# A change to a kernel

A Trainium2 kernel in raw Bass. Each change is traced through the code before it is run; then its result is given, and at the end why.

## The inputs

From the reference program:

~~~python
D_MODEL = 1024
BATCH = 1
SEQ = 256
DEPTH = 1
CHUNK = 64
EPS = 1e-6
D_CONV = D_MODEL
CONV_K = 31
SSM_EXPAND = 2
D_INNER = SSM_EXPAND * D_MODEL
SSM_HEADDIM = 64
SSM_HEADS = D_INNER // SSM_HEADDIM
SSM_GROUPS = 4
SSM_HPG = SSM_HEADS // SSM_GROUPS
SSM_STATE = 128
SSM_CONV_K = 4
N_BRANCHES = 2
IN_GLU = 2 * D_CONV
IN_Z = D_INNER
IN_XBC = D_INNER + 2 * SSM_GROUPS * SSM_STATE
IN_DT = SSM_HEADS
IN_GATE = N_BRANCHES * D_MODEL
D_IN_PROJ = IN_GLU + IN_Z + IN_XBC + IN_DT + IN_GATE
MOE_GROUPS = 8
MOE_EXPERTS_PER_GROUP = 8
N_EXPERTS = MOE_GROUPS * MOE_EXPERTS_PER_GROUP
MOE_TOP_K = 2
D_FF_EXPERT = D_MODEL // 2
MOE_BLOCK = 128
DEPTH_2 = 2
MLA_HEADS = 8
MLA_NOPE = 64
MLA_ROPE = 32
MLA_QK = MLA_NOPE + MLA_ROPE
MLA_V = 64
MLA_Q_RANK = 384
MLA_KV_RANK = 256
ROPE_BASE = 10000.0
Q_BLOCK = 128
GLA_HEADS = 4
GLA_DK = 64
GLA_DV = 128
GLA_GATE_RANK = 16
GLA_TAU = 16.0
GLA_CHUNK = 64
S5_CH = 512
S5_GROUP = 16
S5_GROUPS = S5_CH // S5_GROUP
S5_STATE = 64
def setup_inputs(seed=0):
    out = dict(first_inputs(seed))
    for name, value in second_inputs(seed + 1).items():
        if name != "x":
            out[name + "_2"] = value
    return out
def setup_inputs(seed=0):
    import zlib
    import numpy as np
    out = dict(_drawn_inputs(seed))
    spreads = {}
    factors = {'norm1_g': 7.474,
     'cv_dw_b': 8.0,
     'cv_ln_g': 8.0,
     'cv_ln_b': 8.0,
     'ssm_conv_b': 8.0,
     'd_skip': 99.575,
     'ssm_norm_g': 8.0,
     'b_grp': 8.0,
     'b_er': 7.026,
     'norm1_g_2': 2.864,
     'mla_q_norm_g_2': 8.0,
     'mla_kv_norm_g_2': 8.0,
     'mla_q_head_g_2': 8.0,
     'mla_k_head_g_2': 8.0,
     'gla_b_gate_2': 2.951,
     'gla_out_g_2': 5.898,
     's5_lam_re_2': 64.0,
     's5_lam_im_2': 16.573,
     's5_b_re_2': 31.744,
     's5_b_im_2': 31.768,
     's5_c_re_2': 32.36,
     's5_c_im_2': 32.544,
     's5_log_dt_2': 21.202,
     's5_b_glu_2': 58.622,
     'gate_b_2': 8.0,
     'norm2_g_2': 4.143}
    for name, (base, spread) in spreads.items():
        noise = np.random.default_rng([zlib.crc32(name.encode()), seed]).standard_normal(out[name].shape)
        drawn = base * np.exp(spread * noise) if base else spread * noise
        out[name] = jnp.asarray(drawn.astype(out[name].dtype))
    for name, factor in factors.items():
        out[name] = (out[name] * factor).astype(out[name].dtype)
    return out
~~~

## The kernel

This version passes the check below. Parts that the changes do not touch are left out, as marked.

~~~python
from contextlib import ExitStack
import numpy as np
import concourse.bass as bass
from concourse import mybir
F32 = mybir.dt.float32
I32 = mybir.dt.int32
U32 = mybir.dt.uint32
F32R = mybir.dt.float32r
ALU = mybir.AluOpType
ACT = mybir.ActivationFunctionType
AX = mybir.AxisListType
D = 1024
T = 256
# ... lines 14 to 33 left out
CONST = [("ident", 128), ("ones", 128), ("amask", 128), ("lmask", 128), ("before", 128), ("iota", 256), ("upto", 64),
# ... lines 35 to 37 left out
    at, out = 0, {}
# ... lines 39 to 42 left out
AFTER = {
    "mm_branch": ("ada_columns", 12), "mm_gate": ("ada_rows", 12), "mm_glu": ("cb", 4), "mm_in": ("cs_row", 32), "mm_inner": ("dt_turned", 1),
    "mm_intra": ("mean_sum", 1), "mm_ket": ("mixed", 32), "mm_kv": ("mm_a", 8), "mm_o": ("mm_b", 8), "mm_out": ("mm_dt", 1), "mm_outer": ("mm_f", 32),
    "mm_pt": ("mm_x", 24), "mm_q": ("x_turned", 8),
    "angle": ("ada_row", 12), "eb": ("exp", 32), "exped": ("ln1p", 1), "gate_ln": ("n1", 8), "gelu": ("silu_c", 1), "glu": ("sg", 8),
    "groot": ("uc_high", 8), "gsq": ("xa", 24), "head_root": ("xt", 24), "mg_high": ("yc_high", 8), "n_high": ("z_high", 8), "hid_high": ("zg", 32),
    "at": ("centred", 8), "bc": ("col", 1), "branch": ("conv", 24), "demodulated": ("decay", 32), "fraction": ("dt", 1), "gate_in": ("gt", 4),
    "gqk": ("mod", 12), "h_mid": ("mu", 1), "h_out": ("n1_scaled", 8), "head_sum": ("pads", 2), "hid_low": ("rest", 1), "hid_sq": ("taps", 8),
    "inner": ("ut", 8), "ket": ("uc_low", 8), "latent": ("uc_unit", 8), "mg": ("weighed", 32), "mg_low": ("xdt", 8), "n_low": ("y", 16),
    "n_mid": ("yc", 8), "neg_max": ("yc_low", 8), "oa": ("yz", 16), "ob": ("z_low", 8), "oc": ("zn", 16), "outer": ("eps", 2),
# ... lines 53 to 56 left out
    def after(self, *results):
        for r in results:
            self.e.wait_ge(*r)
        if not results and self.last is not None:
            self.e.wait_ge(*self.last)
            self.last = None
        return self.e
    def done(self, ins, sem=None):
        sem = self.sem if sem is None else sem
        n = self.count[sem.name] = self.count.get(sem.name, 0) + 1
        ins.then_inc(sem, 1)
        self.last = (sem, n)
        return self.last
class Ring:
    def __init__(self, e, banks, named, emptied):
        self.e, self.banks, self.open, self.named, self.emptied = e, list(banks), set(), named, emptied
    def take(self, name):
        b = next(b for b in self.banks if b not in self.open)
        self.banks.remove(b)
        self.banks.append(b)
        self.open.add(b)
        self.named[name] = b
        if b in self.emptied:
            self.e.wait_ge(*self.emptied.pop(b))
        return b
    def until(self, b, sem, n):
        self.open.discard(b)
        self.emptied[b] = (sem, n)
class Kernel:
# ... lines 86 to 88 left out
        self.pb = [ctx.enter_context(nc.psum_tensor(f"pb{i}", [128, 512], F32)) for i in range(8)]
# ... lines 90 to 102 left out
            self.ring = first.enter_context(nc.sbuf_tensor("ring", [128, NSLOT, 4096], F32))
# ... lines 104 to 110 left out
        self.held, self.bank = {}, {}
    def sb(self, name, shape, dt=F32):
        return self.ctx.enter_context(self.nc.sbuf_tensor(name, shape, dt))
    def s(self, name):
        name = AFTER[name][0] if name in AFTER else name
        if name not in self.sems:
            self.sems[name] = self.ctx.enter_context(self.nc.semaphore(f"s_{name}"))
        return self.sems[name]
    def at(self, name, n):
        return self.s(name), AFTER[name][1] + n if name in AFTER else n
    def tiles(self, at, n):
# ... lines 122 to 134 left out
    def group(self, e, out, pairs):
        for i, (l, r) in enumerate(pairs):
            ins = e.matmul(out, l, r, start=(i == 0), stop=(i == len(pairs) - 1))
        return ins
# ... lines 139 to 144 left out
def square(k, o, x, g):
    if g >= 2:
        o.e.wait_ge(*k.at("squared_sum", g - 1))
    o.done(o.after().activation(k.tiles(85 + g % 2, 1)[:, 0, :], x, ACT.Square), k.s("square"))
def square_sum(k, e, g, r, first, last):
# ... lines 150 to 152 left out
    e.matmul(k.pb[SUMS][:, 0:T], k.con("ones"), k.tiles(85 + g % 2, 1)[:, 0, :], start=first, stop=last).then_inc(k.s("squared_sum"), 1)
def root(k, o, r, end, width):
# ... lines 155 to 157 left out
    o.done(o.after().activation(k.tiles(87, 1)[:, 0, :], k.pb[SUMS][:, 0:T], ACT.Sqrt, scale=1.0 / width, bias=k.eps), k.s("root"))
def inverse(k, o, r):
    o.e.wait_ge(*k.at("root", r + 1))
    o.done(o.after().reciprocal(k.tiles(88, 1)[:, 0, :], k.tiles(87, 1)[:, 0, :]), k.s("inverse"))
    return k.tiles(88, 1)[:, 0, :]
# ... lines 163 to 194 left out
def mixer_sp(k, e):
# ... lines 196 to 199 left out
    for n, (what, i) in enumerate(LOADS):
# ... lines 201 to 203 left out
        wide = 32 if what == "dt" else 512
        w = a["w_ada"] if what == "ada" else w_in
        e.dma_start(k.slot(n % 4, [128, 8, wide]), w_tile(w, 0, 8, c0, c0 + wide)).then_inc(k.s(f"slot{n % 4}"), 16)
    for n, (what, i) in enumerate(TAIL_LOADS):
# ... lines 208 to 217 left out
class Mix:
    def __init__(self, k):
        self.n1, self.uc, self.xa, self.z, self.g = k.tiles(0, 8), k.tiles(8, 8), k.tiles(16, 24), k.tiles(40, 16), k.tiles(56, 16)
        self.ut = k.flat(72, 8 * 286).rearrange("p (b n) -> p b n", b=8)
        self.xt = k.flat(81, 3 * 259).rearrange("p (b n) -> p b n", b=3)
        self.sg = k.tiles(52, 4)
        self.g1 = k.gain[:, 0:8]
        self.mr = k.scratch(17, 512)
        sm = k.tiles(89, 4)
# ... lines 227 to 234 left out
        self.yc, self.tmp = k.tiles(16, 8), k.tiles(82, 2)
# ... lines 236 to 239 left out
def ada_rows(k, e, ring, blk):
    w = mixer_slot(k, e, "ada", blk, [128, 8, 512])
    b = ring.take(("ada", blk))
# ... lines 243 to 248 left out
def ada_columns(k, e, ring, blk):
    b = ring.take(("mod", blk))
# ... lines 251 to 255 left out
def mixer_pe(k, e, emptied):
    m_ = Mix(k)
    n1, uc, xa, z = m_.n1, m_.uc, m_.xa, m_.z
    ring = Ring(e, [0, 1, 2, 3, 4, 5, 6], k.bank, emptied)
# ... lines 260 to 269 left out
    def product(name, w, c0, cols=128):
        b = ring.take(name)
        return b, k.group(e, k.pb[b][0:cols, 0:T], [(w[:, i, c0:c0 + cols], rhs[i]) for i in range(8)])
# ... lines 273 to 309 left out
    b = ring.take(("col", 0))
    e.wait_ge(*k.at("rest", 1))
    for i, x in enumerate((m_.dt[:, 0:128], m_.dt[:, 128:256], m_.cs[:, 0:128], m_.cs[:, 128:256], m_.rest)):
# ... lines 313 to 315 left out
    def prepare(grp):
        bm, cm = xa[:, 16 + grp, :], xa[:, 20 + grp, :]
        b = ring.take(("cb", grp))
# ... lines 319 to 323 left out
        for tt in range(2):
            b = ring.take(("xdt", 2 * grp + tt))
# ... lines 326 to 329 left out
    def decay(h):
        b = ring.take(("cs", h))
# ... lines 332 to 335 left out
    def mix(h):
        grp, hh = h // 8, h % 8
        lbuf, xd = m_.lb[h % 4], m_.xdt[grp % 2]
        if hh % 2 == 0:
            sums.append(ring.take(("y", h // 2)))
# ... lines 341 to 373 left out
    b = ring.take(("mean", 0))
    e.wait_ge(*k.at("taps", 8))
    k.group(e, k.pb[b][:, 0:T], [(k.con("ones"), uc[:, m, :]) for m in range(8)]).then_inc(k.s("mean_sum"), 1)
# ... lines 377 to 379 left out
    def halved_product(n, w, c0, x, kt, late):
        b = ring.take(("tail", n))
# ... lines 382 to 409 left out
def mixer_ac(k, e, o):
# ... lines 411 to 447 left out
    o.done(o.after().activation(m_.ex, m_.ex, ACT.Exp, scale=-1.0))
    o.done(o.after().activation(m_.ea, k.par("alog")[0:32, :], ACT.Exp))
    o.done(o.after().activation(m_.ex, m_.ex, ACT.Ln, bias=1.0), k.s("ln1p"))
    fills = [0]
    def filler():
# ... lines 453 to 457 left out
        acc = k.pb[k.bank["f", n]][:, 0:T]
        if n < 16:
            o.done(e.activation(z[:, n, :], acc, ACT.Silu), k.s("zg"))
        else:
            o.done(e.activation(g[:, n - 16, :], acc, ACT.Sigmoid), k.s("zg"))
# ... lines 463 to 469 left out
    for h in range(34):
        if h < 32:
            e.wait_ge(*k.at("decay", h + 1))
            o.done(e.activation(m_.lb[h % 4], m_.lb[h % 4], ACT.Exp), k.s("exp"))
# ... lines 474 to 515 left out
def tail_high(k, o, j):
    shape = tail_shape(j)
    slot, landed = tail_raw(j)
    raw, (low, high) = k.slot(slot, [128] + shape), halves(k, j, shape)
    o.e.wait_ge(*k.at(f"raw{slot}", landed))
# ... lines 521 to 538 left out
def mixer_ve(k, e, o):
# ... lines 540 to 623 left out
    def weigh(h):
        e.wait_ge(*k.at("exp", h + 1))
# ... lines 626 to 665 left out
    mu = k.tiles(88, 1)[:, 0, :]
# ... lines 667 to 683 left out
    for j in range(8):
# ... lines 685 to 688 left out
        for n in range(TAIL_GROUPS[j - 1] if j else 0, TAIL_GROUPS[j]):
            acc = k.pb[k.bank["tail", n]][:, 0:T]
            e.wait_ge(*k.at("mm_tail", n + 1))
            m = n % 8
            if n < 8:
                o.done(e.tensor_tensor(m_.yc[:, m, :], acc, g[:, 8 + m, :], ALU.mult), k.s("tail"))
            elif n < 16:
                t = o.done(e.tensor_tensor(m_.tmp[:, m % 2, :], acc, g[:, m, :], ALU.mult), k.s("tail"))
                o.done(o.after(t).tensor_tensor(m_.yc[:, m, :], m_.yc[:, m, :], m_.tmp[:, m % 2, :], ALU.add), k.s("yc"))
                if m:
                    yc_low(m - 1)
            else:
                o.done(e.scalar_tensor_tensor(k.h[:, m, :], acc, k.mod[:, 16 + m:17 + m], k.h[:, m, :], ALU.mult, ALU.add), k.s("tail"))
# ... lines 702 to 704 left out
class Moe:
    def __init__(self, k):
        self.n2 = k.tiles(0, 8)
        self.nt = k.flat(8, 2048).rearrange("p (t n) -> p t n", t=2)
        self.wr = k.flat(60, 576).rearrange("p (k n) -> p k n", n=72)
        self.at, self.f = 0, k.flat(64, 2048)
# ... lines 711 to 722 left out
        self.xg = [k.tiles(16 + 4 * i, 4).rearrange("p a b -> p (a b)").rearrange("p (k n) -> p k n", n=128) for i in range(2)]
# ... lines 724 to 755 left out
def moe_sp(k, e):
# ... lines 757 to 760 left out
    def quad(q):
# ... lines 762 to 765 left out
        for r, name in enumerate(("w1", "w3", "w2")):
# ... lines 767 to 778 left out
def moe_pe(k, e, emptied):
    v = Moe(k)
    emptied[SUMS] = k.at("root", ROOT["h"] + 1)
    ring = Ring(e, [0, 1, 2, SUMS], k.bank, emptied)
    ones = k.con("ones")
    e.wait_ge(*k.at("w_rt", 16))
    lg = [ring.take(("lg", tt)) for tt in range(2)]
# ... lines 786 to 792 left out
    for tt in range(2):
        for half in range(2):
            b = ring.take(("nt", 2 * tt + half))
# ... lines 796 to 799 left out
    for tt in range(2):
        b = ring.take(("place", tt))
        e.wait_ge(*k.at("asg", tt + 1))
        pairs = [(k.con("before"), v.asg[:, tt, :])] + [(ones, v.asg[:, 0, :])] * tt
        k.group(e, k.pb[b][:, 0:64], pairs).then_inc(k.s("place"), 1)
        ring.until(b, *k.at("pos", tt + 1))
    more = ring.take(("count", 0))
    k.group(e, k.pb[more][0:64, 0:1], [(v.asg[:, i, :], ones[:, 0:1]) for i in range(2)]).then_inc(k.s("counted"), 1)
    def count_more(step):
        p = k.pb[more]
        e.wait_ge(*k.at("blocks", step))
        if step == 1:
            k.group(e, p[0:64, 2:3], [(k.con("upto")[0:64, :], v.nb)]).then_inc(k.s("counted"), 1)
        else:
# ... lines 814 to 816 left out
            ring.until(more, *k.at("dst", 2))
# ... lines 818 to 831 left out
    def quad(q):
# ... lines 833 to 836 left out
        for half in range(2):
            b = ring.take(("xg", 2 * q + half))
            for m in range(4):
                kt = 4 * half + m
                ins = k.group(e, k.pb[b][:, 128 * m:128 * m + 128], [(v.nt[:, tt, kt:1024:8], v.sel[i][:, tt, :]) for tt in range(2)])
# ... lines 842 to 848 left out
        for r in range(2):
            b = ring.take(("h", 2 * q + r))
# ... lines 851 to 860 left out
            if r == 0:
                b = ring.take(("swt", q))
# ... lines 863 to 867 left out
        b = ring.take(("ht", q))
# ... lines 869 to 874 left out
        yb = [ring.take(("yb", 2 * q + c)) for c in range(2)]
# ... lines 876 to 899 left out
def moe_ac(k, e, o):
# ... lines 901 to 938 left out
    o.done(o.after().activation(k.tiles(87, 1)[:, 0, :], k.tiles(89, 1)[:, 0, :], ACT.Sqrt, scale=1.0 / D, bias=k.eps), k.s("root"))
def moe_sum(k, m):
    return k.pb[3 + m // 2][:, 256 * (m % 2):256 * (m % 2) + 256]
def moe_ve(k, e, o):
# ... lines 943 to 1073 left out
    summed = k.tiles(89, 1)[:, 0, :]
# ... lines 1075 to 1088 left out
UNITS += [(f"gate{m}", (2736 + 128 * m, 3248 + 128 * m) if m % 4 == 0 else None, 128 * (m % 4), 128, "ac") for m in range(24)]
AT = {u[0]: i for i, u in enumerate(UNITS)}
NUNIT = len(UNITS)
def emptied(name, l):
    i = AT[name]
    on = UNITS[i][4]
    n = sum(u[4] == on for u in UNITS)
    return f"unit_{on}", l * n + sum(u[4] == on for u in UNITS[:i + 1])
def after_unit(k, e, l, name):
    sem, n = emptied(name, l)
    e.wait_ge(*k.at(sem, n))
class Units:
    def __init__(self, parts, behind=0):
        self.parts, self.behind, self.asked, self.n = parts, behind, 0, 0
    def more(self, count):
        self.asked += count
        while self.n < self.asked - self.behind:
            self.n += next(self.parts)
    def upto(self, name):
        self.asked = max(self.asked, AT[name] + 1)
        while self.n <= AT[name]:
            self.n += next(self.parts)
PHASES = [("squares", 0), ("sums", 0), ("roots", 0), ("latent", 0)]
for _t in range(2):
    PHASES += [(_p, _t) for _p in ("project", "heads", "head_roots", "rope_q", "turn_q", "rope_k", "turn_k", "keep_k")]
for _s in range(4):
    PHASES += [(_p, _s) for _p in ("score", "mask", "exp", "prob", "turn_p", "keep_p")]
# ... lines 1116 to 1130 stand in the diff
        self.oa, self.ob, self.oc = k.tiles(8, 4), k.tiles(12, 4), k.tiles(16, 4)
        self.cq, self.ckv, self.gq, self.gk, self.gr, self.su = (k.tiles(at, n) for at, n in ((20, 3), (23, 2), (25, 2), (27, 2), (29, 4), (33, 4)))
        self.gv = k.flat(37, 1024).rearrange("p (t n) -> p t n", t=2)
        self.gate = k.tiles(41, 24)
        self.kpe = k.misc[:, 192:256].rearrange("p (t n) -> p t n", t=2)
        self.lr = k.tiles(89, 1)[:, 0, :]
        self.qt = k.scratch(0, 2048).rearrange("p (h n) -> p h n", h=8)
        self.kt = k.scratch(8, 2048).rearrange("p (h n) -> p h n", h=8)
        self.qm = k.scratch(16, 768).rearrange("p (h n) -> p h n", h=8)
        self.km = k.scratch(19, 768).rearrange("p (h n) -> p h n", h=8)
        self.pt = [k.scratch(24 + 2 * i, 512).rearrange("p (s n) -> p s n", s=4) for i in range(2)]
        self.v = k.flat(65, 1024).rearrange("p (t h n) -> p t h n", t=2, h=8)
        self.sc = [k.scratch(16 + 4 * i, 1024).rearrange("p (h n) -> p h n", h=4) for i in range(2)]
        self.sq = k.scratch(22, 768).rearrange("p (h n) -> p h n", h=8)
        self.sm = k.tiles(90, 1)[:, 0, :]
        self.rope = k.tiles(91, 2)
        self.bc = k.scratch(28, 512).rearrange("p (t n) -> p t n", t=2)
        self.x = k.scratch(30, 512).rearrange("p (t n) -> p t n", t=2)
        self.eb, self.enb, self.ke, self.gqt, self.gkt, self.ket = (k.scratch(2 * i, 512).rearrange("p (t n) -> p t n", t=2) for i in range(6))
        self.st = k.scratch(14, 768).rearrange("p (i n c) -> p i n c", i=2, n=3)
        self.at = k.scratch(17, 512).rearrange("p (b n) -> p b n", b=2)
        self.gsq, self.groot, self.ginv = (k.scratch(at, 1024).rearrange("p (h n) -> p h n", h=4) for at in (20, 24, 0))
        self.bt = [k.flat(57 + 2 * i, 512).rearrange("p (t n) -> p t n", t=4) for i in range(2)]
        self.ct = [k.flat(61 + 2 * i, 512).rearrange("p (s n) -> p s n", s=16) for i in range(2)]
        buf = [k.flat(69 + 2 * i, 512).rearrange("p (q n) -> p q n", q=2) for i in range(8)]
        self.sn, self.cs, (self.pr, self.pi, self.sx, self.sy) = buf[0:2], buf[2:4], buf[4:8]
        self.sg = k.tiles(69, 4)
# ... lines 1158 to 1160 left out
        self.p = {n: f[:, 16 * i:16 * i + 16] for i, n in enumerate(names)}
        self.p["mag"], self.p["ph"] = k.misc[:, 32:48], k.misc[:, 48:64]
        self.mg, self.tmp, self.mgl, self.mgh = k.tiles(20, 8), k.tiles(28, 2), k.act[:, 60:68, :], k.act[:, 68:76, :]
# ... lines 1164 to 1166 left out
        self.relu, self.hsq = k.tiles(80, 2), k.tiles(82, 2)
# ... lines 1168 to 1173 left out
BRANCHES = (("w_br_mla_2", 0), ("w_br_gla_2", 1), ("w_br_s5_2", 2))
# ... lines 1175 to 1196 left out
def layer_sp(k, e, l, slots):
    a = k.a
    slots.l = l
    if l:
        slots.free = [("ff_low", 2 * NSPLIT * l - 2), ("ff_low", 2 * NSPLIT * l)] + 2 * [("mm_ff", 72 * l)]
    def columns(name, i):
        at = AT[name]
# ... lines 1204 to 1206 left out
    def branch(br, i):
        name = BRANCHES[br][0]
        slots.load(e, name, i, [128, 4, 1024], w_tile(a[name][l], 0, 4, 0, 1024), ("mm_branch", 24 * l + 8 * br + 8))
# ... lines 1210 to 1224 left out
    branch(0, 1)
    branch(1, 2)
    slots.load(e, "raw", 3, [128, 8, 512], ff_source(a, l, 0), ("ff_low", 2 * (NSPLIT * l + 1)))
    columns("gate16", 0)
    columns("gate20", 1)
    branch(2, 2)
    for j in range(1, NSPLIT):
        if j < 3:
            e.wait_ge(*k.at(*slots.free[j % 2]))
        else:
            e.wait_ge(*k.at("ff_low", 2 * (NSPLIT * l + j - 1)))
        e.dma_start(k.slot(j % 2, [128, 8, 512]), ff_source(a, l, j)).then_inc(k.s(f"ff_raw{j % 2}"), 16)
def layer_pe(k, e, l, emptied_by):
    v = Layer(k, l)
    n = v.n
    ring, s5_ring, mla_ring = (Ring(e, banks, k.bank, emptied_by) for banks in ([0, 1], [2, 3], [5, 6, 7]))
    def landed(name, shape):
        i, count = k.held[l, name]
        e.wait_ge(*k.at(f"layer_slot{i}", count))
        return k.slot(i, shape)
    def unit_parts():
        for i, (name, cols, at, wide, on) in enumerate(UNITS):
            if cols:
                w = landed(name, [128, 8, cols[1] - cols[0]])
            b = ring.take(("unit", l, i))
            if i == 0:
                e.wait_ge(*k.at("n_in", 8 * l + 8))
            if name[:-1] in ("kpe", "gv"):
                ts = slice(128 * int(name[-1]), 128 * int(name[-1]) + 128)
                ins = k.group(e, k.pb[b][:, 0:wide], [(n[:, j, ts], w[:, j, at:at + wide]) for j in range(8)])
            else:
                ins = k.group(e, k.pb[b][0:wide, 0:T], [(w[:, j, at:at + wide], n[:, j, :]) for j in range(8)])
# ... lines 1257 to 1260 left out
    units = Units(unit_parts())
    def project(tt, hb, what):
        ts, at = slice(128 * tt, 128 * tt + 128), 4 * l + 2 * tt + hb
        b = mla_ring.take((what, at))
        if what == "q":
            w = landed("wq", [128, 3, 768])
            k.group(e, k.pb[b][:, 0:384], [(v.cq[:, j, ts], w[:, j, 384 * hb:384 * hb + 384]) for j in range(3)]).then_inc(k.s("mm_q"), 1)
            mla_ring.until(b, *k.at("qm", at + 1))
        else:
            w = landed("wk", [128, 2, 1024])
            k.group(e, k.pb[b][:, :], [(v.ckv[:, j, ts], w[:, j, 512 * hb:512 * hb + 512]) for j in range(2)]).then_inc(k.s("mm_kv"), 1)
            mla_ring.until(b, *k.at("v", at + 1))
    def turn_heads(tt, i, x):
        e.wait_ge(*k.at("roped", 4 * l + 2 * tt + i + 1))
        for hb in range(2):
            at = 8 * l + 4 * tt + 2 * i + hb
            b = mla_ring.take(("qkt", at))
# ... lines 1278 to 1281 left out
    def scores(step):
# ... lines 1283 to 1285 left out
        for j2 in range(2):
            at = 8 * l + 2 * step + j2
            b = mla_ring.take(("score", at))
# ... lines 1289 to 1293 left out
    def turn_prob(step):
        e.wait_ge(*k.at("prob", 4 * l + step + 1))
        for kt in range(step // 2 + 1):
            at = prob_turned(l, step, kt)
            b = mla_ring.take(("pt", at))
# ... lines 1299 to 1302 left out
    def attend(step):
        tt, hb = divmod(step, 2)
        b = mla_ring.take(("o", 4 * l + step))
        e.wait_ge(*k.at("pt", prob_turned(l, step, tt) + 1))
        for j in range(4):
            p = 64 * (j % 2)
            ins = k.group(e, k.pb[b][p:p + 64, 128 * (j // 2):128 * (j // 2) + 128], [(v.v[:, kt, 4 * hb + j, :], v.pt[kt][:, j, :]) for kt in range(tt + 1)])
        ins.then_inc(k.s("mm_o"), 1)
        mla_ring.until(b, *k.at("oa", 4 * l + step + 1))
    def main(phase, i):
# ... lines 1313 to 1334 left out
        elif phase == "exp" and i == 0:
            w = landed("lr_gate", [16, 256])
            after_unit(k, e, l, "lr")
            b = mla_ring.take(("gate_in", l))
# ... lines 1339 to 1342 left out
        elif phase == "turn_p":
            turn_prob(i)
        elif phase == "intra":
            attend(3)
            ab = [mla_ring.take(("ga", 2 * l + n)) for n in range(2)]
# ... lines 1348 to 1356 left out
        elif phase == "inside":
            b = mla_ring.take(("ket", l))
# ... lines 1359 to 1364 left out
        elif phase == "state":
            db = [mla_ring.take(("d", 2 * l + n)) for n in range(2)]
            e.wait_ge(*k.at("ket", l + 1))
            after_unit(k, e, l, "gv1")
# ... lines 1369 to 1378 left out
        elif phase == "inner":
            ib = [mla_ring.take(("ib", 2 * l + n)) for n in range(2)]
# ... lines 1381 to 1390 left out
        elif phase == "outer":
            eb = [mla_ring.take(("eb", 2 * l + n)) for n in range(2)]
# ... lines 1393 to 1401 left out
        elif phase == "gss":
            for n in range(2):
                b = mla_ring.take(("gss", 2 * l + n))
# ... lines 1405 to 1407 left out
    def inputs(u):
        c = u // 2
        after_unit(k, e, l, f"su{c}")
        for q in range(2):
            b = s5_ring.take(("s5_in", 16 * l + 2 * u + q))
            r0 = 32 * (2 * (u % 2) + q)
            for i in range(2):
                ins = e.matmul(k.pb[b][:, 256 * i:256 * i + 256], v.bt[i][r0:r0 + 32, c, :], v.su[r0:r0 + 32, c, :], start=True, stop=True)
            s5_ring.until(b, *k.at("demodulated", 16 * l + 2 * u + q + 1))
        ins.then_inc(k.s("mm_in"), 1)
    def outputs(u):
        if u % 2 == 0 and (u or l):
            e.wait_ge(*k.at("s5_y", 4 * l + u // 2))
        e.wait_ge(*k.at("scanned", 8 * l + u + 1))
        for q in range(2):
            r0 = 32 * (2 * (u % 2) + q)
            for j, (z, i) in enumerate(((v.pr, 0), (v.pi, 0), (v.sx, 1), (v.sy, 1))):
                ins = e.matmul(k.pb[4][r0:r0 + 32, 0:T], v.ct[i][:, 2 * u + q, :], z[:, q, :], start=(j == 0), stop=(j == 3))
        ins.then_inc(k.s("mm_out"), 1)
    def space(step, u):
        if step == "make" and u == 2:
            e.wait_ge(*k.at("s5_bc", 320 * (l + 1)))
            inputs(0)
        elif step == "scan" and u < 7:
            inputs(u + 1)
        elif step == "out":
            outputs(u)
        elif step == "last" and u == 2:
            w = landed("glu", [128, 4, 512])
            e.wait_ge(*k.at("gelu", 4 * l + 4))
            for m in range(4):
# ... lines 1439 to 1456 stand in the diff
        wl, wh = halves(k, j, [8, 512])
        c0 = 128 * i
        for kt in range(8):
            xl, xh = x(kt)
            if late:
                e.wait_ge(*k.at(late, late_from + kt + 1))
            e.matmul(k.pb[b][:, 0:T], wh[:, kt, c0:c0 + 128], xh, start=(first and kt == 0), stop=False)
            e.matmul(k.pb[b][:, 0:T], wl[:, kt, c0:c0 + 128], xh, start=False, stop=False)
            ins = e.matmul(k.pb[b][:, 0:T], wh[:, kt, c0:c0 + 128], xl, start=False, stop=(last and kt == 7))
        ins.then_inc(k.s("mm_ff"), 1)
    mid = SQ[f"mid{l}"]
    for j in range(10):
        e.wait_ge(*k.at("ff_low", 2 * (NSPLIT * l + j + 1)))
        for i in range(4):
            m = 4 * j + i
            b = wide.take(("ff", 72 * l + m))
            if j < 2:
                halved_product(b, j, i, lambda kt: (v.mgl[:, kt, :], v.mgh[:, kt, :]), True, True, "mg_low", 8 * l)
                wide.until(b, *k.at("h_mid", 8 * l + m + 1))
                if m >= 2:
                    square_sum(k, e, mid + m - 2, ROOT[f"mid{l}"], m == 2, False)
                if m == 7:
                    square_sum(k, e, mid + 6, ROOT[f"mid{l}"], False, False)
                    square_sum(k, e, mid + 7, ROOT[f"mid{l}"], False, True)
            else:
                halved_product(b, j, i, lambda kt: (v.nl[:, kt, :], v.nh[:, kt, :]), True, True, "n_low", 8 * l)
                wide.until(b, *k.at("relu", 32 * l + m - 7))
    for half in range(2):
        bs = [wide.take(("ff2", 8 * l + 4 * half + i)) for i in range(4)]
        for kb in range(4):
            j = 10 + 4 * half + kb
            e.wait_ge(*k.at("ff_low", 2 * (NSPLIT * l + j + 1)))
            e.wait_ge(*k.at("hid_low", 32 * l + 8 * kb + 8))
            for i in range(4):
                halved_product(bs[i], j, i, lambda kt: (v.low[8 * kb + kt], v.high[8 * kb + kt]), kb == 0, kb == 3)
                if kb == 3:
                    m = 4 * half + i
                    wide.until(bs[i], *k.at("h_out", 8 * l + m + 1))
# ... lines 1495 to 1499 left out
    else:
        for n in range(4):
            b = wide.take(("out", n))
# ... lines 1503 to 1515 left out
def ff_high(k, o, l, j):
# ... lines 1517 to 1519 left out
    elif j == 1:
        o.e.wait_ge(*k.at("ff_low", 2 * (NSPLIT * l + 1)))
        o.e.wait_ge(*k.at("mm_branch", 24 * l + 24))
        o.e.wait_ge(*k.at("mm_unit", NUNIT * (l + 1)))
    else:
        o.e.wait_ge(*k.at("ob", 2 * l + 2))
        o.e.wait_ge(*k.at("oc", l + 1))
    for i in range(2):
        o.done(o.e.activation(high[:, 4 * i:4 * i + 4, :], raw[:, 4 * i:4 * i + 4, :], ACT.Copy), k.s("ff_high"))
def ff_low(k, o, l, j):
    raw, (low, high) = ff_raw(k, o.e, l, j), halves(k, j, [8, 512])
    for i in range(2):
        o.e.wait_ge(*k.at("ff_high", 2 * (NSPLIT * l + j) + i + 1))
        o.done(o.e.tensor_tensor(low[:, 4 * i:4 * i + 4, :], raw[:, 4 * i:4 * i + 4, :], high[:, 4 * i:4 * i + 4, :].bitcast(F32), ALU.subtract), k.s("ff_low"))
# ... lines 1534 to 1580 left out
def layer_ac(k, e, o, l):
# ... lines 1582 to 1585 left out
    def unit_parts():
        for i, (name, cols, at, wide, on) in enumerate(UNITS):
            if on == "ac":
                e.wait_ge(*k.at("mm_unit", NUNIT * l + i + 1))
                acc = k.pb[k.bank["unit", l, i]][:, 0:T]
                if name.startswith("gate"):
                    m = int(name[4:])
                    if m >= 16:
                        e.wait_ge(*k.at("branch", 24 * l + 16))
                    o.done(e.activation(v.gate[:, m % 16, :], acc, ACT.Sigmoid, bias=k.par(f"gateb{l}")[:, m:m + 1]), k.s("unit_ac"))
                else:
                    to, func = unit_place(v, name)
                    o.done(e.activation(to, acc, func), k.s("unit_ac"))
            yield 1
    units = Units(unit_parts(), behind=1)
    def main(phase, i):
        if phase == "squares":
            o.after()
            for n in range(5):
                o.done(e.activation(v.lsq[:, n, :], v.cq[:, n, :] if n < 3 else v.ckv[:, n - 3, :], ACT.Square), k.s("square"))
        elif phase == "roots":
            e.wait_ge(*k.at("squared_sum", SQ[f"ckv{l}"] + 2))
            e.wait_ge(*k.at("inverse", ROOT[f"cq{l}"]))
            o.done(e.activation(k.tiles(87, 1)[:, 0, :], k.pb[SUMS][:, 0:T], ACT.Sqrt, scale=1.0 / 384, bias=k.eps), k.s("root"))
            o.done(e.activation(v.lroot, k.pb[SUMS][:, T:2 * T], ACT.Sqrt, scale=1.0 / 256, bias=k.eps), k.s("root"))
        elif phase == "head_roots":
            e.wait_ge(*k.at("head_sum", 4 * l + 2 * i + 2))
            for n in range(2):
                o.done(e.activation(v.sm[:, 32 * n + 8:32 * n + 16], v.sm[:, 32 * n:32 * n + 8], ACT.Sqrt, scale=1.0 / 96, bias=k.eps), k.s("head_root"))
        elif phase in ("rope_k", "keep_k"):
            n = 0 if phase == "rope_k" else 1
            for hb in range(2):
                at = 8 * l + 4 * i + 2 * n + hb
                e.wait_ge(*k.at("mm_turn", at + 1))
                p = k.pb[k.bank["qkt", at]][0:96, :].rearrange("p (h n) -> p h n", h=4)
                o.done(e.activation((v.qt, v.kt)[n][0:96, 4 * hb:4 * hb + 4, 128 * i:128 * i + 128], p, ACT.Copy), k.s("qkt"))
        elif phase == "exp":
            nk, at = 128 * (i // 2 + 1), 64 + 16 * (i % 2)
            e.wait_ge(*k.at("neg_max", 4 * l + i + 1))
            for j in range(4):
                x = v.sc[i % 2][:, j, 0:nk]
                o.done(e.activation(x, x, ACT.Exp, bias=v.sm[:, at + j:at + j + 1], accum_out=v.sm[:, at + 4 + j:at + 5 + j]), k.s("exped"))
        elif phase == "turn_p" and i == 0:
            e.wait_ge(*k.at("gate_in", 2 * l + 2))
# ... lines 1630 to 1636 stand in the diff
            o.done(e.activation(v.enb, v.bc, ACT.Exp, scale=-1.0), k.s("eb"))
            for n in range(2):
                for c in range(4):
                    s = slice(64 * c, 64 * c + 64)
                    o.done(e.activation(v.ke[:, n, s], v.bc[:, n, s], ACT.Exp, scale=-1.0, bias=v.bc[:, n, 64 * c + 63:64 * c + 64]), k.s("eb"))
        elif phase == "gsq":
            e.wait_ge(*k.at("outer", 2 * l + 2))
            e.wait_ge(*k.at("mm_pt", 6 * l + 6))
            for n in range(2):
                o.done(e.activation(v.gsq[:, 2 * n:2 * n + 2, :], v.ob[:, 2 * n:2 * n + 2, :], ACT.Square), k.s("gsq"))
        elif phase == "groot":
            e.wait_ge(*k.at("mm_o", 4 * l + 4))
            for n in range(2):
                e.wait_ge(*k.at("gss", 2 * l + n + 1))
                o.done(e.activation(v.groot[:, 2 * n:2 * n + 2, :].rearrange("p h n -> p (h n)"), k.pb[k.bank["gss", 2 * l + n]][:, :], ACT.Sqrt,
                                    scale=1.0 / 128, bias=k.eps), k.s("groot"))
    def angle(u):
        if u >= 2:
            e.wait_ge(*k.at("scanned", 8 * l + u - 1))
        for q in range(2):
            o.done(e.activation(v.sn[u % 2][:, q, :], k.con("iota"), ACT.Identity, scale=v.p["ph"][:, 2 * u + q:2 * u + q + 1]), k.s("angle"))
    def table(u):
        s, c = v.sn[u % 2], v.cs[u % 2]
        e.wait_ge(*k.at("fraction", 8 * l + u + 1))
        t = o.done(e.activation(c, s, ACT.Abs))
        o.done(o.after(t).activation(s, s, ACT.Sin, scale=6.283185))
        o.done(e.activation(c, c, ACT.Sin, scale=-6.283185, bias=k.quarter), k.s("waves"))
    def gelu(c):
        e.wait_ge(*k.at("s5_y", 4 * l + c + 1))
        o.done(e.activation(v.oc[:, c, :], v.oc[:, c, :], ACT.Gelu_apprx_tanh), k.s("gelu"))
    def space(step, u):
        if step == "make" and u == 1:
            table(0)
        elif step == "demod" and u < 7:
            angle(u + 1)
        elif step == "scan" and u in (2, 4, 6):
            gelu(u // 2 - 1)
        elif step == "out" and u < 7:
            table(u + 1)
        elif step == "last" and u == 1:
            gelu(3)
        elif step == "last" and u == 2:
            units.upto("gate15")
            e.wait_ge(*k.at("scanned", 8 * l + 8))
            for m in range(4):
                e.wait_ge(*k.at("mm_glu", 4 * l + m + 1))
# ... lines 1683 to 1689 stand in the diff
        e.wait_ge(*k.at("mg", 16 * l + 8 + m + 1))
        o.done(e.activation(v.mgh[:, m, :], v.mg[:, m, :], ACT.Copy), k.s("mg_high"))
    for j in range(NSPLIT):
        if j == 0:
            ff_high(k, o, l, 1)
        elif j == 2:
            root(k, o, ROOT[f"mid{l}"], SQ[f"mid{l}"] + 8, D)
            for m in range(8):
                e.wait_ge(*k.at("n_mid", 8 * l + m + 1))
                o.done(e.activation(v.nh[:, m, :], v.n[:, m, :], ACT.Copy), k.s("n_high"))
            ff_high(k, o, l, 3)
        elif j < NSPLIT - 1:
            ff_high(k, o, l, j + 1)
        if l == 0 and j == 11:
            e.wait_ge(*k.at("hid_low", 32))
            space_steps_ac(k, e, o, 1)
        for i in range(4):
            m = 4 * j + i
            if j < 2:
                e.wait_ge(*k.at("h_mid", 8 * l + m + 1))
                square(k, o, k.h[:, m, :], SQ[f"mid{l}"] + m)
            elif j < 10:
                m -= 8
                e.wait_ge(*k.at("mm_ff", 72 * l + 8 + m + 1))
                if m >= 2:
                    e.wait_ge(*k.at("hid_sq", 32 * l + m - 1))
                o.done(e.activation(v.relu[:, m % 2, :], k.pb[k.bank["ff", 72 * l + 8 + m]][:, 0:T], ACT.Relu), k.s("relu"))
# ... lines 1717 to 1729 left out
def layer_ve(k, e, o, l):
# ... lines 1731 to 1736 left out
    def unit_parts():
        for i, (name, cols, at, wide, on) in enumerate(UNITS):
            if on == "ve":
                e.wait_ge(*k.at("mm_unit", NUNIT * l + i + 1))
                to, _ = unit_place(v, name)
                acc = k.pb[k.bank["unit", l, i]]
                o.done(e.tensor_copy(to, acc[0:16, 0:T] if name == "lr" else acc[:, 0:wide]), k.s("unit_ve"))
            yield 1
    units = Units(unit_parts(), behind=1)
# ... lines 1746 to 1763 left out
    def keep_o(step):
        tt, hb = divmod(step, 2)
        e.wait_ge(*k.at("mm_o", 4 * l + step + 1))
        o.done(e.tensor_copy(v.oa[:, 2 * hb:2 * hb + 2, 128 * tt:128 * tt + 128], k.pb[k.bank["o", 4 * l + step]][:, 0:256].rearrange("p (h n) -> p h n", h=2)), k.s("oa"))
    def main(phase, i):
        if phase == "latent":
            e.wait_ge(*k.at("root", ROOT[f"cq{l}"] + 1))
            inv = k.tiles(88, 1)[:, 0, :]
            o.done(e.reciprocal(inv, k.tiles(87, 1)[:, 0, :]), k.s("inverse"))
            e.wait_ge(*k.at("root", ROOT[f"ckv{l}"] + 1))
            o.done(e.reciprocal(v.linv, v.lroot), k.s("inverse"))
            after_unit(k, e, l, "ckv1")
# ... lines 1776 to 1780 left out
        elif phase == "heads":
# ... lines 1782 to 1792 left out
            for n, x in enumerate((v.qm, v.km)):
# ... lines 1794 to 1799 left out
        elif phase == "mask":
            if i:
                keep_o(i - 1)
            tt, hb = divmod(i, 2)
            nk, ts, sb, at = 128 * (tt + 1), slice(128 * tt, 128 * tt + 128), v.sc[i % 2], 64 + 16 * (i % 2)
            if i >= 2:
                e.wait_ge(*k.at("mm_pt", prob_turned(l, i - 2, 0) + 1))
            else:
                e.wait_ge(*k.at("mm_turn", 8 * l + 8))
            for j2 in range(2):
                n = 8 * l + 2 * i + j2
                sp = k.pb[k.bank["score", n]][:, :].rearrange("p (h n) -> p h n", h=2)
                d = sb[:, 2 * j2:2 * j2 + 2, :]
                e.wait_ge(*k.at("mm_s", n + 1))
                if tt:
                    o.done(e.tensor_scalar(d[:, :, 0:128], sp[:, :, 0:128], scale, None, ALU.mult))
                o.done(e.scalar_tensor_tensor(d[:, :, ts], sp[:, :, ts], scale, am, ALU.mult, ALU.add), k.s("scored"))
            mx = v.sm[:, at:at + 4]
            o.done(o.after().tensor_reduce(mx, sb[:, :, 0:nk], AX.X, ALU.max))
            o.done(o.after().tensor_scalar(mx, mx, -1.0, None, ALU.mult), k.s("neg_max"))
        elif phase == "prob":
            nk, sb, at = 128 * (i // 2 + 1), v.sc[i % 2], 64 + 16 * (i % 2)
            sums, iv = v.sm[:, at + 4:at + 8], v.sm[:, at + 8:at + 12]
            e.wait_ge(*k.at("exped", 16 * l + 4 * i + 4))
            o.done(o.after().reciprocal(iv, sums))
            o.done(o.after().tensor_tensor(sb[:, :, 0:nk], sb[:, :, 0:nk], iv.unsqueeze(2).to_broadcast([128, 4, nk]), ALU.mult), k.s("prob"))
            if i == 0:
                e.wait_ge(*k.at("mm_gate", l + 1))
# ... lines 1828 to 1834 stand in the diff
            e.wait_ge(*k.at("eb", 10 * l + 2))
            o.done(e.tensor_tensor(v.gkt, v.gk, v.enb, ALU.mult), k.s("gqk"))
            e.wait_ge(*k.at("eb", 10 * l + 10))
            o.done(e.tensor_tensor(v.ke, v.ke, v.gk, ALU.mult), k.s("gqk"))
        elif phase == "keep_p":
            for kt in range(i // 2 + 1):
                n = prob_turned(l, i, kt)
                e.wait_ge(*k.at("mm_pt", n + 1))
                if i:
                    e.wait_ge(*k.at("mm_o", 4 * l + i))
                o.done(e.tensor_copy(v.pt[kt].rearrange("p s n -> p (s n)"), k.pb[k.bank["pt", n]][:, :]), k.s("pt"))
            if i == 0:
                e.wait_ge(*k.at("gate_ln", l + 1))
                o.done(o.after().scalar_tensor_tensor(v.x, v.bc, 0.0, v.x, ALU.min, ALU.subtract))
                o.done(o.after().tensor_scalar(v.x, v.x, 1.0 / 16, None, ALU.mult))
                o.after()
                for n in range(2):
                    for c in range(4):
                        s = slice(64 * c, 64 * c + 64)
                        o.done(e.tensor_tensor_scan(v.bc[:, n, s], k.con("ones")[:, 0:64], v.x[:, n, s], 0.0, ALU.mult, ALU.add),
                               k.s("bc") if (n, c) == (1, 3) else None)
        elif phase == "inside":
            keep_o(3)
            e.wait_ge(*k.at("mm_intra", l + 1))
            e.wait_ge(*k.at("mm_pt", 6 * l + 6))
            for b in range(2):
                o.done(e.tensor_tensor(v.at[:, b, :].rearrange("p (s n) -> p s n", s=4), k.pb[k.bank["ga", 2 * l + b]][:, 0:256].rearrange("p (s n) -> p s n", s=4),
# ... lines 1862 to 1876 left out
        elif phase == "inner_kept":
            o4 = v.ob.rearrange("p h (t c n) -> p h t c n", t=2, c=2)
# ... lines 1879 to 1881 left out
        elif phase == "outer_kept":
            e.wait_ge(*k.at("mm_outer", l + 1))
            o.after()
            for hp in range(2):
                for n in range(2):
                    to = v.ob[:, 2 * n + hp, 64:256]
                    o.done(e.tensor_tensor(to, to, k.pb[k.bank["eb", 2 * l + hp]][:, 256 * n + 64:256 * n + 256], ALU.add), k.s("outer") if n else None)
            o.done(o.after().tensor_tensor(v.gr, v.gr, v.ob, ALU.mult))
        elif phase == "ob":
            for n in range(2):
# ... lines 1892 to 1894 left out
                o.done(o.after().scalar_tensor_tensor(v.ob[:, hs, :], v.gr[:, hs, :], k.par(f"gog{l}"), v.ginv[:, hs, :], ALU.mult, ALU.mult), k.s("ob"))
# ... lines 1896 to 1916 left out
    def scan(u):
        s, c = v.sn[u % 2], v.cs[u % 2]
        o.after()
        done = []
        for z, w in ((v.sx, v.pr), (v.sy, v.pi)):
            for q in range(2):
                mg = p["mag"][:, 2 * u + q:2 * u + q + 1].to_broadcast([128, 256])
                t = o.done(e.tensor_tensor_scan(z[:, q, :], mg, w[:, q, :], 0.0, ALU.mult, ALU.add))
# ... lines 1925 to 1927 left out
        o.done(o.after(t1).tensor_tensor(v.sx, v.sx, s, ALU.mult))
        o.done(o.after(t2).tensor_tensor(v.sy, v.sy, c, ALU.mult), k.s("scanned"))
    def s5_y(g):
        e.wait_ge(*k.at("mm_out", 8 * l + 2 * g + 2))
        o.done(e.scalar_tensor_tensor(v.oc[:, g, :], v.su[:, g, :], k.par(f"s5d{l}")[:, g:g + 1], k.pb[4][:, 0:T], ALU.mult, ALU.add), k.s("s5_y"))
    def space(step, u):
        if step == "make" and u == 0:
            fraction(0)
        elif step == "demod":
            if u in (2, 4, 6):
                s5_y(u // 2 - 1)
            demodulate(u)
        elif step == "scan":
            scan(u)
            if u < 7:
                fraction(u + 1)
        elif step == "last" and u == 0:
            s5_y(3)
        elif step == "last" and u == 2:
            e.wait_ge(*k.at("glu", 4 * l + 4))
            o.done(o.after().tensor_tensor(v.oc, v.oc, v.sg, ALU.mult), k.s("oc"))
    e.wait_ge(*k.at("s5_bc", 320 * (l + 1)))
    crb, cib = (p[n].unsqueeze(2).to_broadcast([128, 16, 32]) for n in ("cr", "ci"))
    wide = [b.rearrange("p q n -> p (q n)").rearrange("p (s n) -> p s n", s=16) for b in (v.pr, v.pi, v.sx)]
    o.done(o.after().tensor_tensor(wide[0], v.ct[1], cib, ALU.mult))
    o.done(e.tensor_tensor(wide[1], v.ct[0], cib, ALU.mult))
    t1 = o.done(e.tensor_tensor(wide[2], v.ct[1], crb, ALU.mult))
# ... lines 1955 to 1979 stand in the diff
    def hid_low(m):
        e.wait_ge(*k.at("hid_high", 32 * l + m + 1))
        return o.done(e.tensor_tensor(v.low[m], v.hsq[:, m % 2, :], v.high[m].bitcast(F32), ALU.subtract), k.s("hid_low"))
    low_done = [None, None]
    for j in range(NSPLIT):
        if j == 0:
            ff_low(k, o, l, 1)
        elif j == 2:
            inv = inverse(k, o, ROOT[f"mid{l}"])
            o.after()
            for m in range(8):
                o.done(e.scalar_tensor_tensor(v.n[:, m, :], k.h[:, m, :], k.par(f"n2g{l}")[:, m:m + 1], inv, ALU.mult, ALU.mult), k.s("n_mid"))
            for m in range(8):
                e.wait_ge(*k.at("n_high", 8 * l + m + 1))
                o.done(e.tensor_tensor(v.nl[:, m, :], v.n[:, m, :], v.nh[:, m, :].bitcast(F32), ALU.subtract), k.s("n_low"))
            ff_low(k, o, l, 3)
        elif j < NSPLIT - 1:
            ff_low(k, o, l, j + 1)
        if l == 0 and j == 11:
            space_steps_ve(k, e, o, 1)
        for i in range(4):
            m = 4 * j + i
            if j < 2:
                e.wait_ge(*k.at("mm_ff", 72 * l + m + 1))
                o.done(e.tensor_tensor(k.h[:, m, :], k.pb[k.bank["ff", 72 * l + m]][:, 0:T], k.h[:, m, :], ALU.add), k.s("h_mid"))
            elif j < 10:
# ... lines 2006 to 2023 left out
def layer_po(k, e, l):
# ... lines 2025 to 2028 left out
    for i, part in enumerate(("re", "im")):
# ... lines 2030 to 2081 left out
def lay_out(i):
# ... lines 2083 to 2101 left out
    table = np.zeros((128, sum(w for _, w in PAR)), np.float32)
    for name, (at, width) in offsets(PAR)[0].items():
        table[:cols[name].shape[0], at:at + width] = cols[name]
    line = np.zeros((1, sum(w for _, w in ROWS)), np.float32)
    for name, (at, width) in offsets(ROWS)[0].items():
# ... lines 2107 to 2115 left out
def constants():
# ... lines 2117 to 2122 left out
    made = {"ident": p == q, "ones": np.ones((128, 128)), "amask": np.where(q <= p, 0.0, -3.0e38), "lmask": q >= p,
            "before": p < q, "iota": np.broadcast_to(np.arange(256), (128, 256)), "upto": (p <= q)[:, 0:64],
# ... lines 2125 to 2142 left out
~~~

## The check

Each version is built for the chip and then run in the instruction-level simulator with its race detector on. The run must end, and the outputs must be finite and agree with the reference within bounds. A version can fail by a data race, a semaphore race, a deadlock, NaN or inf, wrong values, a read of memory that it has not written, or a refusal by the build. The simulator fills memory that was never written with NaN and refuses most reads of bytes that still belong to an earlier tile.

## Change 1, to the kernel above

~~~diff
--- before.py
+++ after.py
@@ -1116,15 +1116,20 @@
 PHASES += [(_p, 0) for _p in ("intra", "inside", "ket", "state", "st", "inner", "inner_kept", "outer", "outer_kept", "gsq", "gss", "groot", "ob")]
 SPACE = [("make", _u) for _u in range(3)] + [(_p, _u) for _u in range(8) for _p in ("demod", "scan", "out")] + [("last", _u) for _u in range(3)]
 PHASES += [("rest", 0)] * (2 * len(SPACE) - len(PHASES))
-TILES = [2, 2] + [1] * 27 + [0]
-def weave(units, main, space):
+TILES = [2, 2, 2, 3, 2, 1, 1, 3, 2, 1] + [1] * 12 + [0] * 8
+FIRST_BRANCH = [0] * 23 + [1, 1, 1, 1, 2, 2, 0]
+def weave(units, main, space, first_branch):
     units.upto("kpe1")
     for step, tiles in enumerate(TILES):
         main(*PHASES[2 * step])
+        first_branch(step)
         space(*SPACE[step])
         units.more(tiles)
         main(*PHASES[2 * step + 1])
     units.upto("gate15")
+def first_branch_of(step):
+    at = sum(FIRST_BRANCH[:step])
+    return range(at, at + FIRST_BRANCH[step]) if step >= 0 else range(0)
 class Layer:
     def __init__(self, k, l):
         self.n = k.tiles(0, 8)
@@ -1439,18 +1444,23 @@
                 b = ring.take(("glu", 4 * l + m))
                 k.group(e, k.pb[b][:, 0:T], [(w[:, i, 128 * m:128 * m + 128], v.oc[:, i, :]) for i in range(4)]).then_inc(k.s("mm_glu"), 1)
                 ring.until(b, *k.at("glu", 4 * l + m + 1))
-    weave(units, main, space)
+    def branch(br, m, ring):
+        name, x = BRANCHES[br][0], (v.oa, v.ob, v.oc)[br]
+        w, at = landed(name, [128, 4, 1024]), 24 * l + 8 * br + m
+        e.wait_ge(*k.at(("oa", "ob", "oc")[br], (4 * l + 4, 2 * l + 2, l + 1)[br]))
+        b = ring.take(("branch", at))
+        k.group(e, k.pb[b][:, 0:T], [(w[:, i, 128 * m:128 * m + 128], x[:, i, :]) for i in range(4)]).then_inc(k.s("mm_branch"), 1)
+        ring.until(b, *k.at("branch", at + 1))
+    def first_branch(step):
+        for m in first_branch_of(step):
+            branch(0, m, ring)
+    weave(units, main, space, first_branch)
     emptied_by[4] = k.at("s5_y", 4 * l + 4)
     wide = Ring(e, [0, 1, 2, 3, 4, 5, 6], k.bank, emptied_by)
     ring = wide
-    for br, (name, x) in enumerate(zip([b[0] for b in BRANCHES], (v.oa, v.ob, v.oc))):
-        w = landed(name, [128, 4, 1024])
-        e.wait_ge(*k.at(("oa", "ob", "oc")[br], (4 * l + 4, 2 * l + 2, l + 1)[br]))
+    for br in (1, 2):
         for m in range(8):
-            at = 24 * l + 8 * br + m
-            b = wide.take(("branch", at))
-            k.group(e, k.pb[b][:, 0:T], [(w[:, i, 128 * m:128 * m + 128], x[:, i, :]) for i in range(4)]).then_inc(k.s("mm_branch"), 1)
-            wide.until(b, *k.at("branch", at + 1))
+            branch(br, m, wide)
         if br == 1:
             units.upto("gate23")
     def halved_product(b, j, i, x, first, last, late=None, late_from=0):
@@ -1630,7 +1640,7 @@
             o.done(o.after().activation(v.x, v.bc, ACT.Abs))
             o.done(o.after().activation(v.x, v.x, ACT.Exp, scale=-1.0))
             o.done(o.after().activation(v.x, v.x, ACT.Ln, bias=1.0), k.s("gate_ln"))
-        elif phase == "prob" and i == 3:
+        elif phase == "mask" and i == 3:
             e.wait_ge(*k.at("bc", l + 1))
             e.wait_ge(*k.at("mm_s", 8 * l + 8))
             o.done(e.activation(v.eb, v.bc, ACT.Exp), k.s("eb"))
@@ -1683,7 +1693,7 @@
                 o.done(e.activation(v.sg[:, m, :], k.pb[k.bank["glu", 4 * l + m]][:, 0:T], ACT.Sigmoid, bias=k.par(f"s5bg{l}")[:, m:m + 1]), k.s("glu"))
     e.wait_ge(*k.at("s5_phase", l + 1))
     angle(0)
-    weave(units, main, space)
+    weave(units, main, space, lambda step: None)
     ff_high(k, o, l, 0)
     units.upto("gate23")
     for m in range(8):
@@ -1828,7 +1838,7 @@
                 b = k.pb[k.bank["gate_in", l]]
                 for n in range(2):
                     o.done(e.tensor_scalar(v.bc[:, n, :], b[:, 256 * n:256 * n + 256], k.par(f"glab{l}")[:, n:n + 1], None, ALU.add), k.s("gate_in"))
-        elif phase == "turn_p" and i == 3:
+        elif phase == "exp" and i == 3:
             after_unit(k, e, l, "gr2")
             e.wait_ge(*k.at("eb", 10 * l + 1))
             o.done(o.after().scalar_tensor_tensor(v.gqt, v.gq, 0.125, v.eb, ALU.mult, ALU.mult), k.s("gqk"))
@@ -1955,25 +1965,30 @@
     t2 = o.done(e.tensor_tensor(v.ct[0], v.ct[0], crb, ALU.mult))
     o.done(o.after(t1).scalar_tensor_tensor(v.ct[1], wide[1], -1.0, wide[2], ALU.mult, ALU.subtract), k.s("s5_c"))
     o.done(o.after(t2).tensor_tensor(v.ct[0], v.ct[0], wide[0], ALU.subtract), k.s("s5_c"))
-    weave(units, main, space)
+    def branch(br, m):
+        at = 24 * l + 8 * br + m
+        acc, g = k.pb[k.bank["branch", at]][:, 0:T], v.gate[:, (8 * br + m) % 16, :]
+        e.wait_ge(*k.at("mm_branch", at + 1))
+        after_unit(k, e, l, f"gate{8 * br + m}")
+        if br == 0:
+            o.done(e.tensor_tensor(v.mg[:, m, :], acc, g, ALU.mult), k.s("branch"))
+        else:
+            t = o.done(e.tensor_tensor(v.tmp[:, m % 2, :], acc, g, ALU.mult), k.s("branch"))
+            o.done(o.after(t).tensor_tensor(v.mg[:, m, :], v.mg[:, m, :], v.tmp[:, m % 2, :], ALU.add), k.s("mg"))
+    def first_branch(step):
+        for m in first_branch_of(step - 1):
+            branch(0, m)
+    weave(units, main, space, first_branch)
+    first_branch(len(TILES))
     def mg_low(m):
         e.wait_ge(*k.at("mg_high", 8 * l + m + 1))
         o.done(e.tensor_tensor(v.mgl[:, m, :], v.mg[:, m, :], v.mgh[:, m, :].bitcast(F32), ALU.subtract), k.s("mg_low"))
-    for br in range(3):
+    ff_low(k, o, l, 0)
+    for br in (1, 2):
         for m in range(8):
-            at = 24 * l + 8 * br + m
-            acc, g = k.pb[k.bank["branch", at]][:, 0:T], v.gate[:, (8 * br + m) % 16, :]
-            e.wait_ge(*k.at("mm_branch", at + 1))
-            after_unit(k, e, l, f"gate{8 * br + m}")
-            if br == 0:
-                o.done(e.tensor_tensor(v.mg[:, m, :], acc, g, ALU.mult), k.s("branch"))
-            else:
-                t = o.done(e.tensor_tensor(v.tmp[:, m % 2, :], acc, g, ALU.mult), k.s("branch"))
-                o.done(o.after(t).tensor_tensor(v.mg[:, m, :], v.mg[:, m, :], v.tmp[:, m % 2, :], ALU.add), k.s("mg"))
+            branch(br, m)
             if br == 2 and m:
                 mg_low(m - 1)
-        if br == 0:
-            ff_low(k, o, l, 0)
         if br == 1:
             units.upto("gate23")
     mg_low(7)
~~~

### Trace

1. The diff, in order.
   - `TILES` is reshaped and `FIRST_BRANCH` added: units per step and branch-0 products per step.
   - `weave` calls `first_branch(step)` after its first `main`; `first_branch_of` slices m = 0..7.
   - `layer_pe`: branch 0's eight products move into `weave` on the two-bank `ring` ([0, 1]); branches 1 and 2 stay on `wide`. Semaphores `mm_branch`, `branch`, `oa`.
   - `layer_ac`: the `eb`/`enb`/`ke` exponentials move from `prob` 3 to `mask` 3; `weave` gets a no-op `first_branch`.
   - `layer_ve`: the `gqk` work moves from `turn_p` 3 to `exp` 3. Branch-0 multiplies move into `weave` one step late, and `ff_low(.., 0)` now stands ahead of the loop over branches 1 and 2, which it preceded before too.

2. Schedule arithmetic. Old `TILES`: 2 + 2 + 27 + 0 = 31 over 30 entries. New: 2+2+2+3+2+1+1+3+2+1 = 19 over ten entries, then twelve ones, then eight zeros, so 31 over 30. The last nonzero entry is now step 21; before it was step 28. `FIRST_BRANCH` has 23 + 7 = 30 entries and sums to 8: m = 0, 1, 2, 3 at steps 23, 24, 25, 26, two at step 27, two at step 28. On the Vector side `first_branch_of(step - 1)` gives the same m at steps 24 to 29; the extra call with 30 reads `FIRST_BRANCH[29]` = 0. At step 0 it asks for -1 and receives `range(0)`. Every product has exactly one consumer.

3. Phase positions. `PHASES` has 4 + 16 + 24 + 13 = 57 entries before padding. Thus `intra` is 44, `inside` 45, `ket` 46, `state` 47, `st` 48, `inner` 49, `inner_kept` 50, `outer` 51, `outer_kept` 52, `gsq` 53. Step s runs phases 2s and 2s+1.

4. Is `oa` available at step 23? The tensor queue waits `oa` ≥ 4l+4. The fourth set comes from `keep_o(3)` in `inside`, step 22 on the vector queue, fed by `attend(3)` in `intra`, step 22 on the tensor queue. Both precede the first moved product, so that wait closes.

5. Moved exponentials. In phase `mask` 3 ScalarE waits `bc` ≥ l+1 and `mm_s` ≥ 8l+8. `eb`, at scratch 0, lies over `qt`, whose last reads are the score products counted by `mm_s`. `bc` is set in VectorE's `keep_p` 0, long before. VectorE at `exp` 3 waits `eb` at 10l+1, 10l+2 and 10l+10. Its own `mask` 3 comes before that in program order and does not need `eb`, so no cycle arises; readers keep the same counts.

6. Which banks do the moved products take? `first_branch` calls `branch(0, m, ring)`. `ring` is resolved at the call, before `ring = wide`, so it is the `[0, 1]` ring shared with `b = ring.take(("unit", l, i))`. The other printed phase products use `mla_ring`, `s5_ring` or the fixed `k.pb[4]`, and `glu` takes from `ring` only at ("last", 2), step 29. Takes from `ring` therefore alternate between two banks: the last two units asked occupy one each, then m = 0 reuses the older bank and m = 1 the newer.
   `take` issues `self.e.wait_ge(*self.emptied.pop(b))`, so m = 1 at step 24 cannot start until the newest unit has been evacuated. The `until` of a unit falls in omitted lines, but `emptied(name, l)` yields the `unit_ac` or `unit_ve` count meant for it, and a bank without an `until` would stay open.

7. Which unit is newest? The buffers in `Layer` imply cq 3, ckv 2, gq 2, gk 2, gr 4, su 4, gv 2, kpe 2, lr 1. If cq, ckv and kpe come up to `kpe1`, 15 units plus gates 0..15 follow, which is 31, the sum of `TILES`. So the newest is gate15. Part of the list is omitted, yet the next step depends only on its being the last one asked for.

8. When is the newest unit evacuated? The tensor side has `Units(unit_parts())` with `behind=0`: after step 21 all 31 have been issued. ScalarE has `Units(unit_parts(), behind=1)` and `more` runs `while self.n < self.asked - self.behind`. With 7 units done up front, after step 21 `asked` = 38 and `n` stops at 37, meaning indices 0..36, gate14 last. Steps 22 to 28 call `more(0)`: `asked` stays 38 and nothing advances. The next advance printed on ScalarE is `units.upto("gate15")` in `space("last", 2)`, at step 29. VectorE's copy has the same lag, and gates are marked "ac".
   In the old schedule the lag did no harm: the last unit was issued at step 28, and the next taker of the bank was `glu` at step 29, where ScalarE calls `upto` before waiting on `mm_glu`.

9. Can ScalarE reach step 29 while the tensor queue stands at step 24? Trace of the tensor queue: step 23 runs `ket`, branch m = 0 takes gate14's bank (drained on ScalarE at step 21), then `state`. Step 24 runs `st`, then branch m = 1 takes gate15's bank and waits for gate15's `unit_ac`. Still unissued behind it are `inner` (step 24, second main), `outer` (step 25, second main) and everything later.
   ScalarE at step 26, second main, is phase `gsq`: `e.wait_ge(*k.at("outer", 2 * l + 2))`. That count is raised in VectorE's `outer_kept`, which begins with `e.wait_ge(*k.at("mm_outer", l + 1))`. The `mm_outer` increment belongs to the tensor queue's `outer` phase, behind the blocked take. ScalarE therefore stops at step 26, three steps short of evacuating gate15.

10. Does anything else release the bank? Could m = 0's consumption help? VectorE's branch 0 at step 24 frees gate14's bank, but `take` picks the first of `self.banks` not in `open`, and rotation puts gate15's bank first. `open` no longer holds it once `until` was called, so it is chosen, not skipped. If it were still open, the older bank would be taken; but then a later unit could not recycle banks either, and 38 units on two banks would have failed at build, so each unit must call `until`. The cycle stands: tensor m = 1 → ScalarE gate15 → `gsq` → VectorE `outer_kept` → tensor `outer`.

11. Remaining places, briefly. `mg` at tiles 20..27 overlaps `cq`, `ckv`, `gq` and part of `gk`; VectorE's own `gqk` reads at `exp` 3 precede its branch writes at step 24. The earlier `ff_low(.., 0)` waits on `ff_high`, which ScalarE issues after `weave`, so it is met only later. Neither comes before step 24.

12. Forecast: the wait cycle in layer 0 is fixed by program order on three queues and does not depend on timing. The run should stall with the tensor queue at the second branch-0 product.

Verdict before the run: it deadlocks (chance of passing: 4 in 100).

### Result

The version deadlocked.

~~~text
DeadlockException: Deadlock detected!
simulate(): machine quiescent with 24 timeline(s) still parked — deadlock:
  Core 0: ACT waits for DVE, DVE waits for PE, PE waits for ACT.
  The program has branches, so an instruction said to be still to come may never run.
  Core 0: ACT is stuck at I-20181 (EventSemaphore, just before kernel.py:1656): s_eps (Sem219) is 2 and must be >= 4. DVE I-17515 (TensorTensor, kernel.py:1898) would add 1, but comes 14 instructions after I-17494, where DVE is stuck; 3 more instructions would add to it.
  Core 0: DVE is stuck at I-17494 (TensorCopy, kernel.py:1891): s_dt_turned (Sem154) is 1 and must be >= 2. PE I-8958 (Matmult, kernel.py:1391) would add 1, but comes 20 instructions after I-8936, where PE i
~~~

## Trying a fix

Steps 8 to 10 found this. ACT's `s_eps` ≥ 4 is `outer` in `gsq`. DVE's `s_dt_turned` ≥ 2 is `mm_inner`, so it stops at `inner_kept`, before the named `outer_kept`. PE's own wait is cut off. Zero-tile steps must drain gate15.

~~~diff
--- before.py
+++ after.py
@@ -1103,5 +1103,5 @@
     def more(self, count):
         self.asked += count
-        while self.n < self.asked - self.behind:
+        while self.n < self.asked - (self.behind if count else 0):
             self.n += next(self.parts)
     def upto(self, name):
~~~

At step 22 `more(0)` now evacuates gate15 on ScalarE. Its product was issued at step 21 and its older bank was drained by then, so no new cycle appears. Products m = 1 to 7 then wait only on VectorE multiplies reached earlier, and `glu` follows m = 6 and 7. Counts stay unchanged. The remaining risk is in left-out lines: the slot that holds branch 0's weights, or `ff_high` 0 ahead of the advanced `ff_low`. Chance of passing: 83 in 100.

The patched version passed the check.

The pass confirms that draining gate15 at step 22 ends the cycle; the left-out slot lines and `ff_high` 0 that the forecast doubted did not fail. The patched version was not run on a chip. It cures the fault and gives up the one-unit lag at zero-tile steps. Instead of `lambda step: None`, ScalarE could call `units.upto("gate15")` at step 22, once the product has been issued at step 21. "Products m = 1 to 7 then wait only on VectorE multiplies" is false: m = 1 waits on ScalarE's evacuation of gate15.

## Why change 1 failed

The deciding rule is in the code: each queue's program order and its semaphore waits. A ring's `take` waits for the bank's last evacuation, so that evacuation must stand on its own queue before any wait that needs work behind the `take`.

Before the change gate15 was issued at step 28, and branch 0 ran after the weave.

A chip would likely hang too (not run): these are real waits, and the Trainium skill's page on debugging hangs lists unsatisfiable semaphore waits as a cause.

The trace in hindsight. Steps 7 to 9 decided it: the one-unit lag that `more(0)` never cleared, then the bank taken at step 24.

Step 10's cycle through VectorE `outer_kept` and tensor `outer` holds as a chain of waits, since `outer` is blocked too, but it is not the one reported: VectorE parks earlier, in `inner_kept`, and the tensor phase it needs first is `inner`. Step 9 listed `inner` as blocked but followed `mm_outer`.

The recounts hold: 31 units, 57 phases, `asked` 38, `n` 37, `gsq` at step 26.

Step 6 inferred the unit's `until` and step 7 the unit list from left-out lines. Both agree with the two runs: the failing version stopped in the predicted ring, and the patched version passed. The overlaps in step 11 were not what failed.

To carry over. When work is moved onto a ring shared with units consumed one behind, check that the last unit's evacuation is issued on its engine before any wait that needs the new taker of that bank or work queued behind it; a step that asks for zero more units does not by itself clear the lag.
